# A change to a kernel

A Trainium2 kernel in raw Bass. Each change is traced through the code before it is run; then its result is given, and at the end why.

## The inputs

From the reference program:

~~~python
D_MODEL = 1024
BATCH = 1
SEQ = 512
DEPTH = 1
DEC_BATCH = 8
DEC_SEQ = 8
PAST_LEN = 4096
PAGE_SIZE = 128
N_HEADS = 8
HEAD_K = D_MODEL // N_HEADS
HEAD_V = D_MODEL // N_HEADS
QK_WIDTH = N_HEADS * HEAD_K
V_WIDTH = N_HEADS * HEAD_V
QKV_WIDTH = 2 * QK_WIDTH + V_WIDTH
SHORT_CONV = 4
CHUNK = 64
CONF_WIDTH = D_MODEL
CONF_KERNEL = 31
D_FF = 4 * D_MODEL
EPS = 1e-6
IN_WIDTH = QKV_WIDTH + 2 * N_HEADS + V_WIDTH + 2 * CONF_WIDTH + 2 * D_MODEL
kernel_name = 'hybrid_gdn_conformer_step'
_drawn_inputs = setup_inputs
def setup_inputs(seed: int = 0) -> dict:
    key = jax.random.key(seed)
    ks = jax.random.split(key, 24)
    nrm = jax.random.normal
    x_prompt = nrm(ks[0], (BATCH, SEQ, D_MODEL), jnp.float32)
    x_sample = nrm(ks[1], (DEC_BATCH, DEC_SEQ, D_MODEL), jnp.float32)
    state_delta = nrm(ks[2], (DEPTH, DEC_BATCH, N_HEADS, HEAD_K, HEAD_V), jnp.float32) * HEAD_K ** -0.5
    state_qkv_conv = nrm(ks[3], (DEPTH, DEC_BATCH, SHORT_CONV - 1, QKV_WIDTH), jnp.float32)
    state_conf_conv = nrm(ks[4], (DEPTH, DEC_BATCH, CONF_KERNEL - 1, CONF_WIDTH), jnp.float32)
    w_in = nrm(ks[5], (DEPTH, D_MODEL, IN_WIDTH), jnp.float32) * D_MODEL ** -0.5
    conv_qkv_w = nrm(ks[6], (DEPTH, SHORT_CONV, QKV_WIDTH), jnp.float32) * SHORT_CONV ** -0.5
    a_log = jnp.log(jax.random.uniform(ks[7], (DEPTH, N_HEADS), jnp.float32, 1.0, 16.0))
    dt = jnp.exp(jax.random.uniform(ks[8], (DEPTH, N_HEADS), jnp.float32, np.log(1e-3), np.log(1e-1)))
    dt_bias = dt + jnp.log(-jnp.expm1(-dt))
    delta_norm_g = 1.0 + 0.1 * nrm(ks[9], (DEPTH, HEAD_V), jnp.float32)
    conf_dw_w = nrm(ks[10], (DEPTH, CONF_KERNEL, CONF_WIDTH), jnp.float32) * CONF_KERNEL ** -0.5
    conf_dw_b = 0.02 * nrm(ks[11], (DEPTH, CONF_WIDTH), jnp.float32)
    conf_ln_g = 1.0 + 0.1 * nrm(ks[12], (DEPTH, CONF_WIDTH), jnp.float32)
    conf_ln_b = 0.02 * nrm(ks[13], (DEPTH, CONF_WIDTH), jnp.float32)
    w_out = nrm(ks[14], (DEPTH, D_MODEL, D_MODEL), jnp.float32) * D_MODEL ** -0.5
    g_pre_mix = 1.0 + 0.1 * nrm(ks[15], (DEPTH, D_MODEL), jnp.float32)
    g_post_mix = 1.0 + 0.1 * nrm(ks[16], (DEPTH, D_MODEL), jnp.float32)
    g_pre_ffn = 1.0 + 0.1 * nrm(ks[17], (DEPTH, D_MODEL), jnp.float32)
    g_post_ffn = 1.0 + 0.1 * nrm(ks[18], (DEPTH, D_MODEL), jnp.float32)
    w_up = nrm(ks[19], (DEPTH, D_MODEL, D_FF), jnp.float32) * D_MODEL ** -0.5
    w_down = nrm(ks[20], (DEPTH, D_FF, D_MODEL), jnp.float32) * D_FF ** -0.5
    return {'x_prompt': x_prompt, 'x_sample': x_sample,
            'state_delta': state_delta, 'state_qkv_conv': state_qkv_conv,
            'state_conf_conv': state_conf_conv,
            'w_in': w_in, 'conv_qkv_w': conv_qkv_w, 'a_log': a_log, 'dt_bias': dt_bias,
            'delta_norm_g': delta_norm_g, 'conf_dw_w': conf_dw_w, 'conf_dw_b': conf_dw_b,
            'conf_ln_g': conf_ln_g, 'conf_ln_b': conf_ln_b, 'w_out': w_out,
            'g_pre_mix': g_pre_mix, 'g_post_mix': g_post_mix, 'g_pre_ffn': g_pre_ffn,
            'g_post_ffn': g_post_ffn, 'w_up': w_up, 'w_down': w_down}
def setup_inputs(seed=0):
    import zlib
    import numpy as np
    out = dict(_drawn_inputs(seed))
    spreads = {}
    factors = {'conf_ln_b': 5.136}
    for name, (base, spread) in spreads.items():
        noise = np.random.default_rng([zlib.crc32(name.encode()), seed]).standard_normal(out[name].shape)
        drawn = base * np.exp(spread * noise) if base else spread * noise
        out[name] = jnp.asarray(drawn.astype(out[name].dtype))
    for name, factor in factors.items():
        out[name] = (out[name] * factor).astype(out[name].dtype)
    return out
~~~

## The kernel

This version passes the check below. Parts that the changes do not touch are left out, as marked.

~~~python
from contextlib import ExitStack
import numpy as np
import concourse.bass as bass
import concourse.mybir as mybir
F32 = mybir.dt.float32
F32R = mybir.dt.float32r
BF16 = mybir.dt.bfloat16
ACT = mybir.ActivationFunctionType
ALU = mybir.AluOpType
P = 128
HP = P // 2
D = 1024
H = 8
KB = D // P
SEQ = 512
NS, LS = 8, 8
SMP = NS * LS
TOK = SEQ + SMP
HALF = TOK // 2
TILES = SEQ // P
QK_TAPS, CF_TAPS = 4, 31
EXT = SEQ + QK_TAPS - 1
EXS = LS + QK_TAPS - 1
# ... lines 24 to 33 left out
LEVELS = 7
# ... lines 35 to 41 stand in the diff
PASS_MM = 6 * KB
# ... lines 43 to 66 left out
PARAMS = ["pre_mix", "post_mix", "pre_ffn", "post_ffn", "ln_g", "ln_b", "delta_g"]
TAPW = 3 * QK_TAPS + CF_TAPS + 1
HALO = 3 * NS * (QK_TAPS - 1) + NS * (CF_TAPS - 1)
def build(nc, x_t, w_all, w_log, log_par, consts, params, taps, halos, s_in,
          y_out, s_prompt, s_sample, qkv_rows, conf_rows):
    with ExitStack() as ctx:
        def sb(name, width, dt=F32):
            return ctx.enter_context(nc.sbuf_tensor(name, [P, width], dt))
        def sem(name):
            return ctx.enter_context(nc.semaphore(name))
# ... lines 77 to 88 left out
        x_r = sb("x_r", SEQ, F32R)
        t_r, u_r = sb("t_r", SEQ, F32R), sb("u_r", SEQ, F32R)
        work = sb("work", sum(w for _, w in names))
        at, v, starts = 0, {}, {}
# ... lines 93 to 95 left out
        xt = nc.alloc_sbuf_tensor_at("xt", [P, KB, TOK], F32, offset=work_at)
# ... lines 97 to 101 left out
        def blocks(name, dt=F32):
            return ctx.enter_context(nc.sbuf_tensor(name, [P, KB, TOK], dt))
        in_at = -(-nc.sbuf_base // 32) * 32
        in_hi, in_lo = blocks("in_hi", F32R), blocks("in_lo", F32R)
# ... lines 106 to 112 left out
        p_hi = nc.alloc_sbuf_tensor_at("p_hi", [P, KB, TOK], F32R, offset=conf_at)
        p_lo = nc.alloc_sbuf_tensor_at("p_lo", [P, KB, TOK], F32R, offset=gate_at)
        raw = ctx.enter_context(nc.sbuf_tensor("raw", [P, RING, KB, P], F32))
        w_hi = ctx.enter_context(nc.sbuf_tensor("w_hi", [P, 3, KB, P], F32R))
        w_lo = ctx.enter_context(nc.sbuf_tensor("w_lo", [P, 3, KB, P], F32R))
        cst, masks = sb("cst", WIDE), sb("masks", CONSTS - WIDE, BF16)
        par = sb("par", len(PARAMS) * KB)
        tap = sb("tap", KB * TAPW)
# ... lines 121 to 126 stand in the diff
        q_rows, c_rows = sb("q_rows", 3 * 27), sb("c_rows", 9 * (CF_TAPS - 1))
        csum = sb("csum", TOK)
        q_sq = sb("q_sq", TOK)
# ... lines 130 to 136 stand in the diff
        def lvl(l):
# ... lines 138 to 145 left out
        def quad(ap, i, j):
            return ap[hrows(i), 0:SEQ].rearrange("p (a b) -> p a b", a=TILES)[:, :, hrows(j)]
# ... lines 148 to 163 left out
        def job_ps(j2):
            return ps[:, 2 * j2:2 * j2 + 2, 0:HALF]
        def g(i):
            return ps[:, 4 + i, :]
        def g2(i):
            return ps[:, 4 + i:6 + i, 0:HALF]
        def two(ap):
            return ap.rearrange("p (a b) -> p a b", a=2)
# ... lines 172 to 179 left out
        def wide(nm, first=0):
# ... lines 181 to 187 left out
        def acc4():
            return ps[:, 3]
        def half_ps(h):
            return ps[:, h, 0:HALF]
        def dense_ps(n, j, h):
            return half_ps(2 + h if last(n) and j == 8 else 4 + h if first(n) and j == 2 else h)
        def windows(ap, first, width, a, n, taps):
            v_ = ap[:, first + a * width:first + a * width + 1]
            return bass.AP(v_.tensor, v_.offset, [v_.ap[0], [width, n], [1, LS], [1, taps]])
        def products(i):
            at_ = (i % 2) * SMP * QK_TAPS
            return v["c31"][:, at_:at_ + SMP * QK_TAPS].rearrange("p (s a t) -> p s a t", s=NS, a=LS)
# ... lines 200 to 207 left out
        def seqs(ap, first, width, start, n):
            return ap[:, first:first + NS * width].rearrange("p (s t) -> p s t", s=NS)[
                :, :, start:start + n]
        EXTS = (v["extq"], v["extk"], v["extv"])
        CONV = (v["qc"], v["kc"], v["vc"])
        G, GAM, EGAM, KOF, BETA, NEXT = range(6)
# ... lines 214 to 217 left out
        log_landed, halo_landed, ss_landed = sem("log_landed"), sem("halo_landed"), sem("ss_landed")
# ... lines 219 to 221 left out
        w_high, w_low, job_done = sem("w_high"), sem("w_low"), sem("job_done")
        act_read = sem("act_read")
        dve_read = sem("dve_read")
        in_ready = sem("in_ready")
        par_landed, raw_high, raw_ready = sem("par_landed"), sem("raw_high"), sem("raw_ready")
        w_low_first, quad_sums, pair_read = sem("w_low_first"), sem("quad_sums"), sem("pair_read")
        wlog_ready, log_raw, log_scaled = sem("wlog_ready"), sem("log_raw"), sem("log_scaled")
        squares, sums, scale = sem("squares"), sem("sums"), sem("scale")
        x_scaled, high_ready = sem("x_scaled"), sem("high_ready")
        log_ps, log_zero, log_act, log_dve = sem("log_ps"), sem("log_zero"), sem("log_act"), sem("log_dve")
        cum_ps, cols_ready = sem("cum_ps"), sem("cols_ready")
        gext_ready, halo_used = sem("gext_ready"), sem("halo_used")
        conv4, conv4_done, act_conv = sem("conv4"), sem("conv4_done"), sem("act_conv")
        conv31, conv31_s, conv31_p, conv31_done, conf_ready, csum_done = sem("conv31"), sem("conv31_s"), sem("conv31_p"), sem("conv31_done"), sem("conf_ready"), sem("csum_done")
# ... lines 236 to 240 left out
        conv4_prod = sem("conv4_prod")
# ... lines 242 to 264 left out
        def last(n):
            return isinstance(n, int) and n == H
        def first(n):
            return isinstance(n, int) and n == 0
        def n_is(n, i):
            return isinstance(n, int) and n == i
        def jobs(n):
            return FIRST if first(n) else LAST if last(n) else MIDDLE
        def base(n):
            return 0 if first(n) else PER * n - 2
        def spread(n):
            return FIRST_AT if first(n) else LAST_AT if last(n) else MIDDLE_AT
        def half_slot(n, j, h):
            if first(n) and j == 2:
# ... lines 279 to 284 stand in the diff
            return RAW_SLOT[0 if first(n) else 1][j]
# ... lines 286 to 293 left out
        def w_buf(n, j):
            return W_BUF[0 if first(n) else 2 if last(n) else 1][j]
# ... lines 296 to 311 left out
        def half_of(ap, h):
            return ap[:, h * HALF:(h + 1) * HALF]
# ... lines 314 to 442 left out
        def _(pe):
# ... lines 444 to 462 left out
            def dense(n, s):
                done = sum(spread(n)[:s])
                for i in range(done, done + spread(n)[s]):
# ... lines 466 to 469 left out
                    k, p3 = divmod(r, 3)
                    at, w = base(n) + j, w_buf(n, j)
# ... lines 472 to 478 stand in the diff
                            pe.wait_ge(act_read, 2 * at - 3 + h)
                        else:
                            pe.wait_ge(act_read, 2 if first(n) and j == 3 else 2 * at - 1 + h)
                    a, b = ((w_hi, in_hi), (w_lo, in_hi), (w_hi, in_lo))[p3]
                    t = mm(dense_ps(n, j, h), a[:, w, k], b[:, k, h * HALF:(h + 1) * HALF],
# ... lines 484 to 501 stand in the diff
                    r = mm(dst, a[:, k], half_of(b[:, k], h), start=k == 0 and p3 == 0,
                           stop=k == KB - 1 and p3 == 2)
# ... lines 504 to 506 left out
            def ones_sum(dst, src, start=True, stop=True):
                for h in range(2):
                    r = mm(dst[:, h], con("ones"), src[:, h * HALF:(h + 1) * HALF],
                           start=start, stop=stop)
# ... lines 511 to 524 stand in the diff
                            t = ones_sum(g2(0), o_a[:, 4 * q], q == 0, q == 1)
# ... lines 526 to 546 stand in the diff
                    r = mm(g(2)[0:SMP, 64 * i + 32:64 * i + 40], con(b, SMP), cols[0:SMP, 32:40],
                           start=True, stop=True)
                r.then_inc(cum_ps, 1)
# ... lines 550 to 554 left out
            def phase(n):
                gdn, proj = not first(n), not last(n)
                for s in range(32):
                    if first(n) and s in (12, 16):
                        raw_job((s - 12) // 4)
# ... lines 560 to 567 stand in the diff
                    if s == 0:
# ... lines 569 to 678 left out
                        r = mm(g(1)[:, 0:P], tile(u_all, c), tile(v["vt"], c), start=True,
                               stop=c == 0)
# ... lines 681 to 718 left out
                    if last(n) and s == 13:
                        pe.wait_ge(csum_done, H + 1)
                        ones_sum(job_ps(1), csum).then_inc(mu_ps, 1)
                    if last(n) and s == 20:
                        pe.wait_ge(xc_ready, KB)
                        for k in range(0, KB, 2):
# ... lines 725 to 730 stand in the diff
                phase(n)
# ... lines 732 to 825 left out
        def splits(n, s):
# ... lines 827 to 842 left out
            if last(n) and s in (24, 28):
# ... lines 844 to 850 stand in the diff
                    return j, kind
            return (1, CB) if first(n) and s == 20 else (None, None)
# ... lines 853 to 858 left out
        def _(act):
# ... lines 860 to 862 left out
            def proj_split(n, j):
                act.wait_ge(raw_landed[raw_slot(n, j)], landed(n, j))
                if first(n):
                    if j in (2, 4):
                        act.wait_ge(job_done, j)
                else:
                    act.wait_ge(job_done, 2 * (base(n) + j - w_back(n, j) + 1))
                nc.scalar.copy(w_hi[:, w_buf(n, j)], raw[:, raw_slot(n, j)]).then_inc(w_high, 1)
# ... lines 871 to 889 left out
            for k in range(KB):
                if k % 2 == 0:
                    act.wait_ge(x_landed[k // 2], 16)
                A(p_hi[:, k], xt[:, k], ACT.Copy, scale=pcol("pre_mix", k)).then_inc(raw_high, 1)
                if k == 1:
                    proj_split(0, 0)
# ... lines 896 to 901 stand in the diff
            act.wait_ge(sums, 1)
# ... lines 903 to 925 stand in the diff
                A(sc[:, 80:120], sc[:, 40:80], ACT.Exp, scale=-1.0).then_inc(log_act, 1)
# ... lines 927 to 942 stand in the diff
            def half_read(n, pos, j, h):
                src, at = dense_ps(n, pos, h), slice(h * HALF, (h + 1) * HALF)
                if j == Z:
                    A(v["zs"][:, at], src, ACT.Silu).then_inc(act_read, 1)
# ... lines 947 to 967 left out
            def chunk_u(n, c):
                act.wait_ge(u_ps, TILES * n - 3 + c)
                A(tile(v["u"], c), g(1)[:, 0:P], ACT.Copy,
                  scale=hc[:, 5 * BETA + c:5 * BETA + c + 1]).then_inc(u_ready, 1)
            def samples_u(n):
                act.wait_ge(us_ps, n)
                A(smw(v["u"]), g(1)[0:SMP, P:2 * P], ACT.Copy,
                  scale=hc[0:SMP, 5 * BETA + 4:5 * BETA + 5]).then_inc(us_ready, 1)
            def phase(n):
                gdn = not first(n)
                for s in range(33):
# ... lines 979 to 985 stand in the diff
                        if j == CB:
                            act.wait_ge(zs_ready, n)
                        if j >= Q and gdn:
# ... lines 989 to 995 stand in the diff
                        A(v["eg"][:, 0:SEQ], g(1), ACT.Exp)
# ... lines 997 to 1020 stand in the diff
# ... lines 1021 to 1225 left out
        def _(dve):
            ve = nc.vector
            def tt(out, a, b, op):
                return ve.tensor_tensor(out, a, b, op)
# ... lines 1230 to 1239 left out
            def split_first(j):
                dve.wait_ge(w_high, j + 1)
                w = w_buf(0, j)
                tt(w_lo[:, w], raw[:, raw_slot(0, j)], w_hi[:, w].bitcast(F32), ALU.subtract).then_inc(w_low_first, 1)
            dve.wait_ge(par_landed, 16)
            for k in range(KB):
                dve.wait_ge(raw_high, k + 1)
                stt(p_lo[:, k], xt[:, k], pcol("pre_mix", k), p_hi[:, k].bitcast(F32),
                    ALU.mult, ALU.subtract).then_inc(raw_ready, 1)
# ... lines 1249 to 1263 stand in the diff
            ve.memset(sma("db"), 0.0)
            for ap in (sma("dm"), sma("qk"), wide("u", SEQ), v["gks"], v["hms"]):
                ve.memset(padding(ap), 0.0)
# ... lines 1267 to 1272 stand in the diff
                    tt(o_a[:, k], xt[:, k], inv, ALU.mult).then_inc(x_scaled, 1)
                if k:
# ... lines 1275 to 1304 stand in the diff
                dve.wait_ge(cum_ps, 1)
                ve.tensor_copy(cols[:, 40:80], g(2)[:, 0:40]).then_inc(log_dve, 1)
# ... lines 1307 to 1319 left out
            def conf_samples(h, half):
                n_ = NS // 2
                at = SEQ + half * n_ * LS
                dve.wait_ge(conv31_p, 2 * h + half + 1)
# ... lines 1324 to 1351 stand in the diff
                dve.wait_ge(ss_decayed, n)
                tt(v["ss"], v["ss"], ps[:, 4:6, :].rearrange("p a b -> p (a b)"),
                   ALU.add).then_inc(ss_ready, 1)
            def head(n, s):
# ... lines 1356 to 1365 stand in the diff
                    tt(pr(v["gk"]), g4(0), hcol(EGAM), ALU.mult)
# ... lines 1367 to 1445 left out
                if s == 31 and not last(n):
# ... lines 1447 to 1449 left out
                    tt(v["db"], o, v["at"], ALU.mult).then_inc(o_scaled, 1)
# ... lines 1451 to 1462 stand in the diff
                if gdn and s in rest:
                    t = CF_TAPS - sum(rest.values()) + sum(rest[x] for x in rest if x < s)
                    conf_taps(n - 1, t, t + rest[s])
# ... lines 1466 to 1479 stand in the diff
                        dve.wait_ge(taps_landed, 16)
                    if first(n):
# ... lines 1482 to 1494 stand in the diff
                    qkv_conv(n, i, 2 * half, 2 * half + 2)
            def head_cols(n):
                if isinstance(n, int):
                    src = cols[:].rearrange("p (a h) -> p a h", h=H)[:, :, n - 1:n]
                else:
                    src = cols[:].rearrange("p (a h) -> p a h", h=H)[:, :, bass.ds(n - 1, 1)]
                dve.wait_ge(cols_ready, 2)
                dve.wait_ge(next_ready, 1)
                ve.tensor_copy(hc[:].unsqueeze(2), src).then_inc(hc_ready, 1)
            def phase(n):
                gdn = not first(n)
# ... lines 1506 to 1517 stand in the diff
                        tt(cols[:, 200:240], cols[:, 200:240], g(2)[:, P:P + 40], ALU.mult).then_inc(next_ready, 1)
# ... lines 1519 to 1529 left out
                    if last(n) and 22 <= s < 26:
                        for k in (2 * s - 44, 2 * s - 43):
                            if k == 0:
                                dve.wait_ge(ln_scale, 2)
                            tt(two(conf[:, k]), two(conf[:, k]), job_ps(1), ALU.mult).then_inc(ln_scaled, 1)
# ... lines 1535 to 1542 stand in the diff
                            tt(conf[:, k], conf[:, k], gate[:, k], ALU.mult).then_inc(b_gated, 1)
# ... lines 1544 to 1551 stand in the diff
            with dve.Fori(2, H) as n:
# ... lines 1553 to 1683 left out
        def _(pool):
            gp = nc.gpsimd
            def tt(out, a, b, op):
                return gp.tensor_tensor(out, a, b, op)
            def proj_split(n, j):
                pool.wait_ge(w_high, base(n) + j + 1)
                w = w_buf(n, j)
                tt(w_lo[:, w], raw[:, raw_slot(n, j)], w_hi[:, w].bitcast(F32), ALU.subtract).then_inc(w_low, 1)
# ... lines 1692 to 1695 left out
            def gate_b(h):
                k = KB - 1
                pool.wait_ge(b_silu, k + 1)
                pool.wait_ge(act_read, 2 * (base(H) + 2 + k) + 1 + h)
                c_ = half_of(conf[:, k], h)
# ... lines 1701 to 1706 stand in the diff
            def level(n, l):
# ... lines 1708 to 1714 left out
                    r = gp.tensor_copy(pair2(cr, 0), quad(v["at"], 0, 1))
# ... lines 1716 to 1720 left out
            def phase(n):
                gdn, proj = not first(n), not last(n)
                if gdn:
# ... lines 1724 to 1727 left out
                    tt(v["hms"][0:SMP], con("below", SMP)[:, 0:SMP], hcol_s(NEXT, SMP), ALU.mult).then_inc(hm_ready, 1)
                for s in range(33):
# ... lines 1730 to 1737 stand in the diff
                        tt(v["zs"], v["zs"], v["sig"], ALU.mult).then_inc(zs_ready, 1)
                    if proj and s == (20 if first(n) else 2):
# ... lines 1740 to 1768 left out
                    if j is not None and j >= Q:
# ... lines 1770 to 1775 left out
                        gp.tensor_copy(q_rows[:, 27 * i + 3:27 * i + 27].rearrange("p (s t) -> p s t", s=NS),
                                       seqs(EXTS[i], EXT, EXS, LS, 3)).then_inc(qrows_ready, 1)
                        pool.wait_ge(taps_cur, 2 * n + 1)
# ... lines 1779 to 1788 stand in the diff
                        else:
                            src = conf[:, bass.ds(n - 1, 1)].rearrange("p a b -> p (a b)")
                        pool.wait_ge(csum_done, n)
# ... lines 1792 to 1886 left out
    def put(nm, value, at=0):
# ... lines 1888 to 1945 left out
    par = np.zeros((P, len(PARAMS), KB), np.float32)
# ... lines 1947 to 1981 left out
~~~

## The check

Each version is built for the chip and then run in the instruction-level simulator with its race detector on. The run must end, and the outputs must be finite and agree with the reference within bounds. A version can fail by a data race, a semaphore race, a deadlock, NaN or inf, wrong values, a read of memory that it has not written, or a refusal by the build. The simulator fills memory that was never written with NaN and refuses most reads of bytes that still belong to an earlier tile.

## Change 1, to the kernel above

~~~diff
--- before.py
+++ after.py
@@ -35,7 +35,7 @@
 STEPS = LEVELS + 1
 LEVELS_S = 3
 Z, GA, GB, CA, CB, Q, K, V = range(8)
-FIRST = {0: CA, 1: CB, 2: Q, 3: K, 4: V}
+FIRST = {0: CA, 1: CB, 2: K, 3: Q, 4: V}
 MIDDLE = {0: Q, 1: K, 2: V, 3: CA, 4: CB, 5: Z, 6: GA}
 LAST = {0: Z, 1: GA, 2: GB, 3: GB, 4: GB, 5: GB, 6: GB, 7: GB, 8: GB, 9: GB}
 PER = len(MIDDLE)
@@ -121,6 +121,7 @@
         halo = sb("halo", HALO)
         lpar = sb("lpar", 2 * H)
         wlog = sb("wlog", KB * 2 * H)
+        wl_r = sb("wl_r", KB * 4 * H, F32R)
         cols = sb("cols", 6 * 5 * H)
         hc = sb("hc", 30)
         qt, ct = sb("qt", 3 * QK_TAPS), sb("ct", CF_TAPS + 1)
@@ -130,7 +131,9 @@
         ps = ctx.enter_context(nc.psum_tensor("ps", [P, 8, 512], F32))
         mask_at = sum(w for _, w in names[:[nm for nm, _ in names].index("u")])
         mask_in = work[:, mask_at:mask_at + CONSTS - WIDE]
-        inv, log_rows = v["zs"], v["vt"][0:2 * H, 0:TOK]
+        inv, log_rows = v["zs"], v["vt"][0:4 * H, 0:TOK]
+        wl_r3 = wl_r[:].rearrange("p (k c) -> p k c", k=KB)
+        wlog3 = wlog[:].rearrange("p (k c) -> p k c", k=KB)
         def con(nm, rows=P):
             a, b = OFF[nm]
             return cst[0:rows, a:b] if b <= WIDE else masks[0:rows, a - WIDE:b - WIDE]
@@ -279,6 +282,8 @@
                 return 20
             at = PASS_MM * (j - 3 if first(n) else j) + PASS_MM // 2 * (h + 1)
             return next(s for s in range(32) if sum(spread(n)[:s + 1]) >= at)
+        def turn(n, i):
+            return (1, 0, 2)[i] if first(n) else i
         def kind_at(n, kind):
             return next(j for j, k in jobs(n).items() if k == kind)
         def raw_slot(n, j):
@@ -472,7 +477,10 @@
                     if r == 0:
                         if h == 0:
                             pe.wait_ge(w_high, at + 1)
-                            pe.wait_ge(w_low, at + 1)
+                            if first(n):
+                                pe.wait_ge(w_low_first, j)
+                            else:
+                                pe.wait_ge(w_low, at + 1)
                         if last(n) and j == 8:
                             pe.wait_ge(ln_scaled, KB)
                         elif last(n) and j == 9:
@@ -484,18 +492,6 @@
                            start=r == 0, stop=r == PASS_MM // 2 - 1)
                     if r == PASS_MM // 2 - 1:
                         t.then_inc(job_done, 1)
-            def both_halves():
-                pe.wait_ge(w_high, 3)
-                pe.wait_ge(w_low, 3)
-                for k in range(KB):
-                    pe.wait_ge(in_ready, k + 1)
-                    for p3, (a, b) in enumerate(((w_hi, in_hi), (w_lo, in_hi), (w_hi, in_lo))):
-                        for h in range(2):
-                            r = mm(dense_ps(0, 2, h), a[:, w_buf(0, 2), k], b[:, k, h * HALF:(h + 1) * HALF],
-                                   start=k == 0 and p3 == 0, stop=k == KB - 1 and p3 == 2)
-                    if k == 4:
-                        log_transposes()
-                r.then_inc(job_done, 2)
             def half_mm(dst, m, off, h, k):
                 u, l_ = weight(m, off)
                 for p3, (a, b) in enumerate(((u, in_hi), (l_, in_hi), (u, in_lo))):
@@ -511,14 +507,20 @@
                 return r
             def raw_job(j):
                 pe.wait_ge(w_high, j + 1)
-                pe.wait_ge(w_low_first, j + 1)
+                if j == 2:
+                    pe.wait_ge(w_low, 3)
+                    pe.wait_ge(scale, 1)
+                else:
+                    pe.wait_ge(w_low_first, j + 1)
                 for k in range(KB):
                     pe.wait_ge(raw_ready, k + 1)
                     for p3, (a, b) in enumerate(((w_hi, p_hi), (w_lo, p_hi), (w_hi, p_lo))):
                         for h in range(2):
                             r = mm(ps[:, 2 * j + h, 0:HALF], a[:, w_buf(0, j), k], b[:, k, h * HALF:(h + 1) * HALF],
                                    start=k == 0 and p3 == 0, stop=k == KB - 1 and p3 == 2)
-                    if j == 1 and k == 1:
+                    if j == 2 and k == 3:
+                        log_transposes()
+                    if j == 1 and k == 4:
                         pe.wait_ge(consts_landed, 16)
                         for q in range(2):
                             pe.wait_ge(quad_sums, q + 1)
@@ -526,21 +528,22 @@
                         t.then_inc(sums, 1)
                 r.then_inc(job_done, 2)
             def logits():
-                pe.wait_ge(wlog_ready, 1)
+                pe.wait_ge(wlog_ready, 2)
                 for h in range(2):
                     for k in range(KB):
-                        r = mm(g2(2)[0:2 * H, h], wlog[:, 16 * k:16 * k + 16], xt[:, k, h * HALF:(h + 1) * HALF],
-                               start=k == 0, stop=k == KB - 1)
+                        for b in (p_hi, p_lo):
+                            r = mm(g2(2)[0:4 * H, h], wl_r[:, 32 * k:32 * k + 32], half_of(b[:, k], h),
+                                   start=k == 0 and b is p_hi, stop=k == KB - 1 and b is p_lo)
                 r.then_inc(log_raw, 1)
             def log_transposes():
                 pe.wait_ge(log_zero, 1)
                 for t in range(5):
                     n = P if t < TILES else SMP
-                    r = nc.tensor.transpose(g(3)[0:n, 16 * t:16 * t + 16], log_rows[:, P * t:P * t + n],
-                                            con("ident", 2 * H)[:, 0:2 * H])
+                    r = nc.tensor.transpose(g(3)[0:n, 32 * t:32 * t + 32], log_rows[:, P * t:P * t + n],
+                                            con("ident", 4 * H)[:, 0:4 * H])
                 r.then_inc(log_ps, 1)
             def decay_sums():
-                pe.wait_ge(log_dve, 4)
+                pe.wait_ge(log_dve, 6)
                 mm(g(2)[:, P:P + 40], cst[:, 0:P], cols[:, 160:200], start=True, stop=True)
                 for i, (a, b) in enumerate((("tri", "tri_s"), ("suf", "suf_s"))):
                     mm(g(2)[:, 64 * i:64 * i + 32], con(a), cols[:, 0:32], start=True, stop=True)
@@ -560,8 +563,8 @@
                     dense(n, s)
                     if first(n) and s == 19:
                         logits()
-                        both_halves()
-                    if first(n) and s == 25:
+                        raw_job(2)
+                    if first(n) and s == 28:
                         decay_sums()
                     if not gdn:
                         continue
@@ -725,6 +728,9 @@
                             pe.wait_ge(xc_pair, k // 2 + 1)
                             r = ones_sum(job_ps(1), xc_squares(k), k == 0, k == KB - 2)
                         r.then_inc(var_ps, 1)
+            pe.wait_ge(csum_done, 1)
+            for _ in range(5):
+                mm(g(3), csum[:, 0:P], csum[:, 0:SEQ], start=True, stop=True)
             phase(0)
             phase(1)
             with pe.Fori(2, H) as n:
@@ -844,7 +850,7 @@
                 out += [(8, ("out", off)) for off in ((0, 1) if s == 24 else (2,))]
             return out
         def conv_slots(n, d):
-            return (24 + d, 28 + d, 32) if first(n) else (6 + d, 11 + d, 15 + d)
+            return 6 + d, 11 + d, 15 + d
         def evac(n, s):
             for j, kind in jobs(n).items():
                 if not (first(n) and j < 2) and half_slot(n, j, 1) + 1 == s:
@@ -896,6 +902,9 @@
             proj_split(0, 1)
             for k in range(4):
                 A(o_a[:, 2 * k:2 * k + 2], xt[:, 2 * k:2 * k + 2], ACT.Square).then_inc(squares, 1)
+                if k == 0:
+                    act.wait_ge(log_landed, 32)
+                    nc.scalar.copy(wl_r3[:, :, 0:2 * H], wlog3).then_inc(wlog_ready, 1)
             proj_split(0, 2)
             proj_split(0, 3)
             act.wait_ge(consts_landed, 16)
@@ -903,23 +912,22 @@
             A(two(inv), g2(0), ACT.Ln, scale=1.0 / D, bias=con("eps")).then_inc(scale, 1)
             act.wait_ge(scale, 1)
             A(inv, inv, ACT.Exp, scale=-0.5).then_inc(scale, 1)
+            proj_split(0, 4)
             for k in range(KB):
                 act.wait_ge(x_scaled, k + 1)
                 A(in_hi[:, k], o_a[:, k], ACT.Copy, scale=pcol("pre_mix", k)).then_inc(high_ready, 1)
                 if k == 3:
                     act.wait_ge(pair_read, 1)
                     act.sem_inc(act_read, 2)
-            proj_split(0, 4)
-            act.wait_ge(pair_read, 2)
-            A(v["sig"], v["sig"], ACT.Sigmoid).then_inc(act_read, 2)
             def logits():
-                sc = v["um"][:, 200:440]
-                lp = g(3)[:, 0:80].rearrange("p (t c) -> p t c", t=5)
-                act.wait_ge(log_landed, 32)
-                act.wait_ge(log_dve, 1)
+                sc = v["um"][:, 200:520]
+                lp = sc[:, 240:320].rearrange("p (t c) -> p t c", t=5)
+                act.wait_ge(log_dve, 3)
                 A(cols[:, 160:200].rearrange("p (t h) -> p t h", t=5), lp[:, :, 0:H],
                   ACT.Sigmoid).then_inc(log_act, 1)
                 A(sc[:, 40:80], sc[:, 0:40], ACT.Abs).then_inc(log_act, 1)
+                act.wait_ge(pair_read, 2)
+                A(v["sig"], v["sig"], ACT.Sigmoid).then_inc(act_read, 2)
                 log_exp()
                 A(sc[:, 160:168], lpar[:, H:2 * H], ACT.Exp)
                 act.wait_ge(log_act, 2)
@@ -927,16 +935,17 @@
                 act.wait_ge(log_act, 3)
                 A(sc[:, 120:160], sc[:, 80:120], ACT.Ln, bias=1.0).then_inc(log_act, 1)
             def decay_exps():
-                act.wait_ge(log_dve, 5)
+                act.wait_ge(log_dve, 6)
                 A(cols[:, 200:240], cols[:, 0:40], ACT.Exp).then_inc(next_exp, 1)
+                act.wait_ge(cum_ps, 1)
                 A(cols[:, 80:120], g(2)[:, 0:40], ACT.Exp).then_inc(cols_ready, 1)
                 A(cols[:, 120:160], g(2)[:, 64:104], ACT.Exp).then_inc(cols_ready, 1)
             def conv_silu(n, i):
-                act.wait_ge(conv4_done, 3 * n + i + 1)
+                act.wait_ge(conv4_done, 3 * n + turn(n, i) + 1)
                 A(CONV[i][:, 0:SEQ], acc4(), ACT.Silu)
                 A(CONV[i][:, SEQ:TOK], CONV[i][:, SEQ:TOK], ACT.Silu).then_inc(act_conv, 1)
             def square_k(n):
-                act.wait_ge(act_conv, 3 * n + 2)
+                act.wait_ge(act_conv, 3 * n + turn(n, 1) + 1)
                 A(v["vt"][:, 0:TOK], v["kc"], ACT.Square).then_inc(k_sq, 1)
             def square_q():
                 A(q_sq[:], v["qc"], ACT.Square, scale=P * EPS ** 0.5)
@@ -979,7 +988,7 @@
                     if first(n):
                         casts(n, s)
                     pos, j = evac_first(n, s)
-                    if pos is not None and not (last(n) and pos == 7):
+                    if pos is not None and not (last(n) and pos == 7) and not (first(n) and pos == 2):
                         act.wait_ge(job_done, 2 * (base(n) + pos) + 1)
                         if j == GA:
                             act.wait_ge(zs_ready if last(n) else gext_ready, n if last(n) else n + 1)
@@ -989,7 +998,10 @@
                             act.wait_ge(qrows_ready, 3 * n - 2 + j - Q)
                         half_read(n, pos, j, 0)
                     pos, j = evac(n, s)
-                    if pos is not None and not (first(n) and j == CB) and not (last(n) and pos in (7, 9)):
+                    if first(n) and pos == 2:
+                        act.wait_ge(pair_read, 3)
+                        act.sem_inc(act_read, 2)
+                    elif pos is not None and not (first(n) and j == CB) and not (last(n) and pos in (7, 9)):
                         act.wait_ge(job_done, 2 * (base(n) + pos) + 2)
                         half_read(n, pos, j, 1)
                     if gdn and s == 4:
@@ -997,24 +1009,26 @@
                         A(sm(v["eg"], P), g(3)[:, 0:SMP], ACT.Exp).then_inc(eg_ready, 1)
                     if not first(n):
                         casts(n, s)
-                    if not last(n) and s in conv_slots(n, 2)[not first(n):2 if first(n) else 3]:
+                    if first(n) and s == 26:
+                        decay_exps()
+                        conv_silu(n, 1)
+                        square_k(n)
+                    if first(n) and s == 28:
+                        conv_silu(n, 0)
+                        square_q()
+                    if not first(n) and not last(n) and s in conv_slots(n, 2)[1:]:
                         conv_silu(n, conv_slots(n, 2).index(s))
                     if n_is(n, 1) and s == 1:
                         conv_silu(0, 2)
                     if first(n) and s == 20:
                         logits()
-                    if first(n) and s == 27:
-                        decay_exps()
-                    if gdn and s == (11 if last(n) else 23 if n_is(n, 1) else 19):
+                    if gdn and s == (11 if last(n) else 23):
                         act.wait_ge(conv31_done, n)
                         dst = conf[:, n - 1] if isinstance(n, int) else \
                             conf[:, bass.ds(n - 1, 1)].rearrange("p a b -> p (a b)")
                         A(dst[:, 0:SEQ], acc31(), ACT.Identity, bias=ct[:, CF_TAPS:CF_TAPS + 1])
                         A(dst[:, SEQ:TOK], v["c31"][:, SEQ:TOK], ACT.Identity,
                           bias=ct[:, CF_TAPS:CF_TAPS + 1]).then_inc(conf_ready, 1)
-                    if first(n) and s == 31:
-                        square_k(n)
-                        square_q()
                     if last(n) and s == 14:
                         act.wait_ge(mu_ps, 1)
                         A(job_ps(1), job_ps(1), ACT.Copy, scale=1.0 / D).then_inc(mu_ready, 1)
@@ -1249,15 +1263,17 @@
                 if k == 1:
                     split_first(0)
             split_first(1)
-            dve.wait_ge(log_landed, 32)
-            wl = wlog[:].rearrange("p (k c) -> p k c", k=KB)
-            tt(wl, wl, par[:, 0:KB].unsqueeze(2).to_broadcast([P, KB, 2 * H]), ALU.mult).then_inc(wlog_ready, 1)
             for k in range(0, KB, 2):
                 dve.wait_ge(squares, k // 2 + 1)
                 tt(o_a[:, k], o_a[:, k], o_a[:, k + 1], ALU.add).then_inc(pair_sums, 1)
+                if k == 0:
+                    dve.wait_ge(wlog_ready, 1)
+                    tt(wl_r3[:, :, 2 * H:4 * H], wlog3, wl_r3[:, :, 0:2 * H].bitcast(F32),
+                       ALU.subtract).then_inc(wlog_ready, 1)
                 if k % 4:
                     dve.wait_ge(pair_sums, k // 2 + 1)
                     tt(o_a[:, k - 2], o_a[:, k - 2], o_a[:, k], ALU.add).then_inc(quad_sums, 1)
+            split_first(3)
             dve.wait_ge(masks_landed, 16)
             ve.tensor_copy(masks[:], mask_in).then_inc(pads_ready, 1)
             dve.wait_ge(pads_ready, 1)
@@ -1267,6 +1283,18 @@
             for nm in ("us", "cs0", "cs1"):
                 ve.memset(wide(nm), 0.0)
             ve.memset(padding(v["vts"]), 0.0).then_inc(pads_ready, 1)
+            def logits():
+                sc = v["um"][:, 200:520]
+                lp = g(3)[:, 0:160].rearrange("p (t i c) -> p t i c", t=5, i=2)
+                both_ = sc[:, 240:320].rearrange("p (t c) -> p t c", t=5)
+                dve.wait_ge(log_ps, 1)
+                ve.tensor_copy(both_, lp[:, :, 0]).then_inc(log_dve, 1)
+                dve.wait_ge(log_dve, 1)
+                tt(both_, both_, lp[:, :, 1], ALU.add).then_inc(log_dve, 1)
+                dve.wait_ge(log_dve, 2)
+                tt(sc[:, 0:40].rearrange("p (t h) -> p t h", t=5), both_[:, :, H:2 * H],
+                   lpar[:, 0:H].unsqueeze(1).to_broadcast([P, 5, H]), ALU.add).then_inc(log_dve, 1)
+            dve.wait_ge(log_landed, 32)
             dve.wait_ge(scale, 2)
             for k in range(KB + 1):
                 if k < KB:
@@ -1275,30 +1303,35 @@
                     dve.wait_ge(high_ready, k)
                     stt(in_lo[:, k - 1], o_a[:, k - 1], pcol("pre_mix", k - 1),
                         in_hi[:, k - 1].bitcast(F32), ALU.mult, ALU.subtract).then_inc(in_ready, 1)
-                if k in (3, KB):
-                    j, dst = (0, v["c4"]) if k == 3 else (1, v["sig"])
-                    dve.wait_ge(job_done, 2 * j + 2)
-                    tt(two(dst), job_ps(j), two(inv), ALU.mult).then_inc(pair_read, 1)
-                if k == 4:
+                if k == 0:
+                    dve.wait_ge(job_done, 2)
+                    tt(two(v["c4"]), job_ps(0), two(inv), ALU.mult).then_inc(pair_read, 1)
+                if k == 3:
                     dve.wait_ge(log_raw, 1)
-                    tt(two(log_rows), g2(2)[0:2 * H], two(inv[0:2 * H]), ALU.mult).then_inc(log_scaled, 1)
+                    tt(two(log_rows), g2(2)[0:4 * H], two(inv[0:4 * H]), ALU.mult).then_inc(log_scaled, 1)
                     dve.wait_ge(log_scaled, 1)
-                    ve.memset(g(3)[:, 0:80], 0.0)
+                    ve.memset(g(3)[:, 0:160], 0.0)
                     ve.memset(g(2)[:, 0:128], 0.0).then_inc(log_zero, 1)
-            def logits():
-                sc = v["um"][:, 200:440]
-                r3 = lambda ap: ap.rearrange("p (t h) -> p t h", t=5)
-                dve.wait_ge(log_ps, 1)
-                lp = g(3)[:, 0:80].rearrange("p (t c) -> p t c", t=5)
-                tt(r3(sc[:, 0:40]), lp[:, :, H:2 * H], lpar[:, 0:H].unsqueeze(1).to_broadcast([P, 5, H]),
-                   ALU.add).then_inc(log_dve, 1)
+                if k == 5:
+                    logits()
+            dve.wait_ge(job_done, 4)
+            tt(two(v["sig"]), job_ps(1), two(inv), ALU.mult).then_inc(pair_read, 1)
+            split_first(4)
+            def raw_k():
+                e = EXTS[1]
+                dve.wait_ge(job_done, 6)
+                tt(e[:, 3:3 + HALF], dense_ps(0, 2, 0), inv[:, 0:HALF], ALU.mult)
+                tt(e[:, 3 + HALF:EXT], dense_ps(0, 2, 1)[:, 0:SEQ - HALF], inv[:, HALF:SEQ], ALU.mult)
+                tt(seqs(e, EXT, EXS, 3, LS), dense_ps(0, 2, 1)[:, SEQ - HALF:HALF].rearrange("p (s t) -> p s t", s=NS),
+                   inv[:, SEQ:TOK].rearrange("p (s t) -> p s t", s=NS), ALU.mult).then_inc(pair_read, 1)
+            raw_k()
             def log_decay():
                 sc = v["um"][:, 200:440]
                 r3 = lambda ap: ap.rearrange("p (t h) -> p t h", t=5)
                 dve.wait_ge(log_act, 4)
-                dve.wait_ge(log_dve, 1)
+                dve.wait_ge(log_dve, 3)
                 stt(sc[:, 200:240], sc[:, 0:40], 0.0, sc[:, 120:160], ALU.max, ALU.add).then_inc(log_dve, 1)
-                dve.wait_ge(log_dve, 2)
+                dve.wait_ge(log_dve, 4)
                 stt(r3(cols[:, 0:40]), r3(sc[:, 200:240]), -1.0,
                     sc[:, 160:168].unsqueeze(1).to_broadcast([P, 5, H]), ALU.mult, ALU.mult).then_inc(log_dve, 2)
             def decay_copy():
@@ -1324,28 +1357,32 @@
                 ve.tensor_reduce(v["c31"][:, at:at + n_ * LS].rearrange("p (s a) -> p s a", s=n_), conf_products(),
                                  mybir.AxisListType.X, ALU.add).then_inc(conv31_s, 1)
             def qkv_conv(n, i, a, b):
-                e, out = EXTS[i], acc4()
+                e, out, at = EXTS[i], acc4(), turn(n, i)
                 if a == 0:
-                    dve.wait_ge(act_read, 2 * (base(n) + kind_at(n, Q + i) + 1))
+                    if first(n) and at == 0:
+                        dve.wait_ge(pair_read, 3)
+                    else:
+                        dve.wait_ge(act_read, 2 * (base(n) + kind_at(n, Q + i) + 1))
                     dve.wait_ge(halo_used, 4 * n + 1 + i)
-                if a == 0 and i == 0:
-                    dve.wait_ge(gext_ready, n + 1 if first(n) else n)
+                if a == 0 and at == 0:
+                    if not first(n):
+                        dve.wait_ge(gext_ready, n)
                 elif a == 0:
-                    dve.wait_ge(act_conv, 3 * n + i)
+                    dve.wait_ge(act_conv, 3 * n + at)
                 for t in range(a, b):
                     w = qt[:, QK_TAPS * i + t:QK_TAPS * i + t + 1]
                     if t == 0:
                         ve.tensor_scalar(out, e[:, 0:SEQ], w, None, ALU.mult).then_inc(conv4, 1)
                         continue
-                    dve.wait_ge(conv4, 15 * n + 5 * i + t)
+                    dve.wait_ge(conv4, 15 * n + 5 * at + t)
                     stt(out, e[:, t:t + SEQ], w, out, ALU.mult, ALU.add).then_inc(conv4, 1)
                 if b == QK_TAPS:
                     if i == 0 and not first(n):
                         dve.wait_ge(qd_ready, n)
-                    dve.wait_ge(conv4_prod, 3 * n + i + 1)
-                    ve.tensor_reduce(CONV[i][:, SEQ:TOK].rearrange("p (s a) -> p s a", s=NS), products(i),
+                    dve.wait_ge(conv4_prod, 3 * n + at + 1)
+                    ve.tensor_reduce(CONV[i][:, SEQ:TOK].rearrange("p (s a) -> p s a", s=NS), products(at),
                                      mybir.AxisListType.X, ALU.add).then_inc(conv4, 1)
-                    dve.wait_ge(conv4, 15 * n + 5 * i + 5)
+                    dve.wait_ge(conv4, 15 * n + 5 * at + 5)
                     dve.sem_inc(conv4_done, 1)
             def sample_state(n):
                 dve.wait_ge(ss_ps, n)
@@ -1356,10 +1393,6 @@
                 if s == 0:
                     dve.wait_ge(k_scale, 2 * n)
                     tt(two(v["kn"]), two(v["kc"]), g2(0), ALU.mult).then_inc(k_ready, 1)
-                if s == 1 and n_is(n, 1):
-                    for ap in (x_r, u_r):
-                        ve.memset(quad(ap, 0, 1).bitcast(F32), 0.0)
-                        ve.memset(quad(ap, 1, 0).bitcast(F32), 0.0)
                 if s == 2:
                     dve.wait_ge(kv_tr, 2 * n - 1)
                     dve.wait_ge(hc_ready, n)
@@ -1451,12 +1484,11 @@
                     dve.wait_ge(o_scaled, n)
                     dve.wait_ge(zs_ready, n + 1)
                     stt(o, v["db"], pcol("delta_g", 0), v["zs"], ALU.mult, ALU.mult).then_inc(head_out, 1)
-            early = {1: 3, 2: 1, 3: 3, 8: 2}
-            early_8 = {1: 3, 2: 2, 6: 2, 8: 2}
-            late = {22: 2, 23: 2, 24: 4, 25: 2, 26: 2, 27: 2, 28: 2, 29: 1, 30: 3, 31: 2}
-            late_1 = {24: 4, 25: 2, 26: 3, 27: 2, 28: 3, 29: 2, 30: 4, 31: 2}
-            late_0 = {21: 3, 22: 2, 25: 2, 26: 1, 27: 1, 29: 1, 30: 1, 31: 1}
-            early_1 = {1: 3, 2: 1, 3: 3, 8: 2, 10: 1, 12: 1, 16: 1, 18: 1, 19: 2, 20: 2, 21: 2}
+            early = {1: 3, 2: 1, 3: 3, 8: 2, 17: 1, 19: 1, 20: 1, 21: 1}
+            early_8 = {1: 3, 2: 2, 6: 2, 7: 2, 8: 4}
+            late = {24: 2, 25: 2, 26: 3, 27: 2, 28: 3, 29: 1, 30: 3, 31: 2}
+            late_0 = {30: 2, 31: 1}
+            early_1 = {1: 3, 2: 1, 3: 3, 5: 1, 6: 2, 8: 2, 10: 1, 12: 1, 14: 1, 16: 2, 17: 1, 18: 2, 19: 2, 20: 3, 21: 3}
             def convolutions(n, s):
                 gdn, proj = not first(n), not last(n)
                 rest = early_8 if last(n) else early_1 if n_is(n, 1) else early
@@ -1466,14 +1498,14 @@
                 samples = (3, 6) if last(n) else (14, 18)
                 if gdn and s in samples:
                     conf_samples(n - 1, samples.index(s))
-                if gdn and s == (10 if last(n) else 21 if n_is(n, 1) else 18):
+                if gdn and s == (10 if last(n) else 21):
                     dve.wait_ge(conv31, 31 * n)
                     dve.wait_ge(conv31_s, 2 * n)
                     dve.sem_inc(conv31_done, 1)
                 if gdn and proj and s == 4:
                     ve.tensor_copy(qt[:], tap_of(n)[:, 0:3 * QK_TAPS]).then_inc(taps_cur, 1)
                     dve.wait_ge(taps_cur, 2 * n + 1)
-                if proj and s == (20 if first(n) else 23 if n_is(n, 1) else 21):
+                if proj and s == (20 if first(n) else 23):
                     if gdn:
                         dve.wait_ge(conf_ready, n)
                     else:
@@ -1482,13 +1514,18 @@
                         ve.tensor_copy(qt[:], tap_of(n)[:, 0:3 * QK_TAPS]).then_inc(taps_cur, 1)
                     ve.tensor_copy(ct[:], tap_of(n)[:, 3 * QK_TAPS:TAPW]).then_inc(taps_cur, 1)
                     dve.wait_ge(taps_cur, 2 * n + 2)
+                if proj and s == (30 if first(n) else 23):
                     dve.wait_ge(gext_ready, n + 1)
-                own = late_0 if first(n) else late_1 if n_is(n, 1) else late
+                own = late_0 if first(n) else late
                 if proj and s in own:
                     t = sum(own[x] for x in own if x < s)
                     conf_taps(n, t, t + own[s])
-                if first(n) and s in (24, 28):
-                    qkv_conv(n, (s - 24) // 4, 0, QK_TAPS)
+                if first(n) and s == 20:
+                    qkv_conv(n, 1, 0, 2)
+                    log_decay()
+                    qkv_conv(n, 1, 2, QK_TAPS)
+                if first(n) and s == 24:
+                    qkv_conv(n, 0, 0, QK_TAPS)
                 halves = (4, 7, 10, 12, 14, 16)
                 if gdn and proj and s in halves:
                     i, half = divmod(halves.index(s), 2)
@@ -1506,12 +1543,8 @@
                 if gdn and not n_is(n, 1):
                     head_cols(n)
                 for s in range(32):
-                    if first(n) and s == 20:
-                        logits()
                     if not gdn:
                         convolutions(n, s)
-                    if first(n) and s == 22:
-                        log_decay()
                     if first(n) and s == 29:
                         dve.wait_ge(next_exp, 1)
                         dve.wait_ge(cols_ready, 2)
@@ -1535,8 +1568,8 @@
                     if gdn:
                         head(n, s)
                         convolutions(n, s)
-                    if last(n) and s in (25, 26, 27, 29, 30):
-                        ks = {25: (0, 1), 26: (2,), 27: (3, 4), 29: (5,), 30: (6,)}[s]
+                    if last(n) and s in (25, 26, 27, 30):
+                        ks = {25: (0, 1), 26: (2,), 27: (3, 4), 30: (5, 6)}[s]
                         for k in ks:
                             dve.wait_ge(b_silu, k + 1)
                             dve.wait_ge(act_read, 2 * (base(H) + 2 + k) + 2)
@@ -1544,8 +1577,10 @@
                         for k in ks:
                             dve.wait_ge(b_gated, k + 1)
                             tt(conf[:, k], conf[:, k], o_a[:, k], ALU.add).then_inc(mixed, 1)
+                    if first(n) and s == 29:
+                        dve.wait_ge(log_dve, 7)
+                        head_cols(1)
                 if first(n):
-                    head_cols(1)
                     qkv_conv(n, 2, 0, QK_TAPS)
             phase(0)
             phase(1)
@@ -1701,6 +1736,7 @@
                 tt(c_, c_, half_of(gate[:, k], h), ALU.mult).then_inc(b_gated_p, 1)
             pool.wait_ge(w_low_first, 2)
             pool.sem_inc(w_low, 2)
+            pool.wait_ge(quad_sums, 2)
             proj_split(0, 2)
             def bc(ap):
                 return ap.unsqueeze(1).to_broadcast([P, TILES, P])
@@ -1730,8 +1766,15 @@
                     for m, off in splits(n, s):
                         if isinstance(off, tuple):
                             split(8, off[1])
+                        elif first(n) and s < 23:
+                            pool.wait_ge(w_low_first, off)
+                            pool.sem_inc(w_low, 1)
                         else:
                             proj_split(m, off)
+                    if first(n) and s == 23:
+                        pool.wait_ge(x_scaled, KB)
+                        for ap in (x_r, u_r):
+                            gp.memset(ap[:].bitcast(F32), 0.0)
                     pos, j = evac(n, s)
                     if j == GA:
                         pool.wait_ge(act_read, 2 * (base(n) + pos) + 2)
@@ -1779,10 +1822,10 @@
                         pool.wait_ge(halo_used, 4 * n + 1 + i)
                         if not first(n) or i == 2:
                             pool.wait_ge(conv4_done, 3 * n + i - 1)
-                        tt(products(i), windows(EXTS[i], EXT, EXS, 0, NS, QK_TAPS),
+                        tt(products(turn(n, i)), windows(EXTS[i], EXT, EXS, 0, NS, QK_TAPS),
                            qt[:, QK_TAPS * i:QK_TAPS * i + QK_TAPS].unsqueeze(1).unsqueeze(1).to_broadcast(
                                [P, NS, LS, QK_TAPS]), ALU.mult).then_inc(conv4_prod, 1)
-                    if gdn and s == (12 if last(n) else 23 if n_is(n, 1) else 20):
+                    if gdn and s == (12 if last(n) else 23):
                         pool.wait_ge(conf_ready, n)
                         if isinstance(n, int):
                             src = conf[:, n - 1]
~~~

### Trace

1. Hunks in order.
 - `FIRST`: K becomes job 2, Q job 3.
 - New SBUF `wl_r` (F32R, 1 KiB a partition).
 - `log_rows` grows to 32 rows; `turn` is added.
 - PE: `w_low_first` waits, `both_halves` removed, `raw_job(2)` on banks 4 and 5, logits from `p_hi`/`p_lo`, 32-column transposes, `log_dve` waits renumbered, five warm-up matmuls into bank 7.
 - ACT: `wl_r` copy, sigmoid of `sig` moved, `decay_exps` waits changed, conv/square calls moved to s 26 and 28.
 - DVE: low part of `wl_r`, `split_first(3)` and `split_first(4)`, new `logits`, `raw_k`, conv turns, tap schedules, `head_cols(1)` moved.
 - Pool: waits, memset of `x_r`/`u_r`, `products(turn)`.

2. Weight splits. DVE runs `split_first` for 0, 1, 3, 4, so `w_low_first` reads 1, 2, 3, 4. `pe.wait_ge(w_low_first, j)` with j=3 wants 3 and with j=4 wants 4; both match. Pool's `pool.wait_ge(w_low_first, off)` with `pool.sem_inc(w_low, 1)` continues from 3 after `proj_split(0, 2)`. Job 4's low write follows DVE's `dve.wait_ge(job_done, 4)`, so job 1 has finished with its buffer. This closes.

3. Logits arithmetic. `p_hi + p_lo` is x·pre_mix, and `wl_r` holds the high part of `wlog` in columns 0:16 and the low part in 16:32 of each k. The 32 output rows are transposed to 32 columns, and `lp[:, :, 0]` plus `lp[:, :, 1]` adds the parts. Each DVE instruction there has one PSUM tensor operand. `wlog_ready` is 1 from ACT, then 2 from DVE, which waited for 1; PE waits for 2. Dropping the old scaling of `wlog` by par is right because `p_hi` already carries it. The width of `um` is left out, so `v["um"][:, 200:520]` cannot be checked, nor whether `um` overlaps `xt`, whose blocks 6 and 7 are still unread at k=5.

4. Semaphore `log_dve`. New `logits` gives 1, 2, 3; `log_decay` gives 4 and then 6; the copy in `decay_copy` gives 7. PE waits for 6, ACT for 3 and 6, DVE for 1 to 4 and 7. All counts match.

5. Banks. `raw_job(2)` writes banks 4 and 5, which held the sums; `pe.wait_ge(scale, 1)` follows ACT's Ln read. `raw_k` reads them after `job_done` 6. Job 3 reuses banks 0 and 1 after `act_read` 2, which follows `pair_read` 1. Bank 7 is written by the warm-up, then logits, then zeroed by DVE after `log_raw`, then transposed into after `log_zero`. The initial write of `csum` is left out; PE waits for `csum_done` 1.

6. Does ACT's `g(2)[:, 0:40]` read meet DVE's read in `decay_copy`? ACT no longer waits for that copy; both wait for `cum_ps`. The Trainium skill's PSUM page says reads by ScalarE and VectorE of one bank and quadrant collide. The call of `decay_copy` is left out. If it stands after DVE's s=24, DVE has already passed `dve.wait_ge(act_conv, 3 * n + at)` with value 1 in `qkv_conv(n, 0, ...)`. That increment comes from ACT's `conv_silu(n, 1)`, issued behind `decay_exps` on a queue the skill calls strict FIFO. Placement after s=24 would rule out a meeting; the printed lines do not settle it.

7. Stalls in phase 0. ACT at s=26 waits for `cum_ps`, which PE raises at s=28 after `log_dve` 6 from DVE's s=20. `log_decay` needs `log_act` 4 from ACT's s=20, and ACT's logits need `log_dve` 3 from before the phase. PE's job 4 needs `act_read` 7 and 8, from ACT's reads of job 3; the exact slots depend on `FIRST_AT`, left out. With 96 matmuls spread over s 20 to 31 the reads would fall by s=26, and evacuation stands ahead of `decay_exps` in the step. No cycle appears.

8. Conv order. K has turn 1→0, Q 0→1, V 2. `conv4` waits are 5·at+t: K 1 to 3 and 5, Q 6 to 8 and 10. `conv4_prod` wants 1, then 2; Pool visits K at position 2 and Q at position 3. V reuses product buffer 0 after `conv4_done` 1, K's. Before DVE reads extk it waits for `pair_read` 3, its own `raw_k` writes: the code guards same-engine reads of fresh data. The `raw_k` column ranges are 288, 224 and 64, the whole of TOK.

9. Tap totals. Phase 0 does 2+1=3 and `early_1` sums to 28, giving 31. `late` sums to 18 and `early` to 13, giving 31; `early_8` sums to 13. These close.

10. ACT squares. At s=26: `conv_silu(n, 1)` then `square_k(n)`, whose `act.wait_ge(act_conv, 3 * n + turn(n, 1) + 1)` is `act_conv >= 1`, K's own completion. At s=28: `conv_silu(n, 0)` then `square_q()`. The silu pair writes `CONV[0]`, which is `v["qc"]`, and its second instruction raises `act_conv` to 2. `square_q` is one line, `A(q_sq[:], v["qc"], ACT.Square, ...)`, with no wait in it or before it. Is `act_conv` 2 waited for elsewhere on ACT first? Before the change both squares stood at s=31 and `square_k` waited for 3·0+2 = 2, covering Q and K. Now `square_k` ran two steps before `square_q` and waited for 1 only. In middle phases turn(n, 1)+1 is still 2, so they keep the cover.

11. Does ACT's queue order close that read? FIFO issue is not completion. The Trainium skill's VectorE page measures stale same-engine reads with no semaphore and gives a ScalarE accumulator case too; AWS's compiler also wants a semaphore there. This kernel guards such reads elsewhere, as in `act.wait_ge(scale, 1)` ahead of the in-place Exp on `inv`. The body of helper `A` is left out, but explicit waits around its calls speak against it adding one. The read therefore follows the write of the same bytes, back to back, with nothing ordering them.

12. Remaining places. Pool's memset of `x_r`/`u_r` waits for `x_scaled` KB. `qrows_ready` 1 now means K's rows, yet Q's conv waited for Pool's later product, so extq's reuse in phase 1 is covered by that chain. `head_cols(1)` waits for 7, `cols_ready` and `next_ready`.

13. Weighing. The certain fault is the unguarded read of `v["qc"]` in `square_q()` at s=28 of phase 0, present on every schedule. The shared read of bank 6 and the width of `um` stay possible only. The forecast is a data race reported on `qc` between the silu writes and the square.

Verdict before the run: it fails with a data race (chance of passing: 14 in 100).

### Result

The version failed with a semaphore race.

~~~text
SemaphoreRace: SP (I-88) waits for semaphore $120 w_low >= 3, which can be met by Pool (I-8775) (incremented it to 3) and also by Pool (I-8777) (incremented it to 4): on hardware the wait may pass after either.
~~~

## Trying a fix

SP's `w_low >= 3` can be met by either of two Pool increments. The one to 3 is likely the completion of the subtract in `proj_split(0, 2)`, after `pool.sem_inc(w_low, 2)`. The one to 4 is the new `pool.sem_inc(w_low, 1)`. Before it stands only `pool.wait_ge(w_low_first, off)`, which follows DVE's splits 0, 1 and 3, not Pool's subtract. The sequencer can therefore add 1 while the subtract still runs, so a count of 3 need not mean job 2 is split. PE's `pe.wait_ge(w_low, 3)` is exposed too. Pool has to wait for its earlier count before each bare increment; this mends every waiter. Separately, step 10's unguarded `square_q()` needs `act_conv` 2. Other printed bare increments follow counted completions.

~~~diff
--- before.py
+++ after.py
@@ -1016,4 +1016,5 @@
                     if first(n) and s == 28:
                         conv_silu(n, 0)
+                        act.wait_ge(act_conv, 2)
                         square_q()
                     if not first(n) and not last(n) and s in conv_slots(n, 2)[1:]:
@@ -1769,4 +1770,5 @@
                         elif first(n) and s < 23:
                             pool.wait_ge(w_low_first, off)
+                            pool.wait_ge(w_low, off)
                             pool.sem_inc(w_low, 1)
                         else:
~~~

Pool's increment to 4 now follows the completion that makes 3, and the one to 5 follows 4, provided the left-out `splits` gives 3 and then 4. Neither new wait needs anything later on its own queue: `w_low` comes from earlier Pool work, and `act_conv` 2 from the silu just issued. Remaining risks are faults the first message hid, such as the width of `um`, the moved memset of `x_r` and `u_r`, or phase 0's other reordered counts. Chance of passing: 66 in 100.

The patched version failed with a data race.

~~~text
RaceCondition: Single-core race (core 0)
READ(in_hi) without proper synchronization with prior op WRITE(in_hi) which is Activation instruction #24, but this READ is only synchronized with Activation instructions through #23.
Prior Instruction I-5868 : ACT Activation wait:S[x_scaled]>=4 out=[dt.float32r@in_hi_set+1728:[[4608, 128], [1, 576]]] in=[dt.float32@o_a_set+1728:[[4608, 128], [1, 576]], 0, dt.float32@par_set+3:[[56, 128], [1, 1]], 0] func=ActivationFunctionType.Copy  update:S[high_ready]++1
Current Instruction I-679 :  PE Matmult out=[dt.float32@ps_set:[[4096, 128], [1, 288]]] in=[dt.float32r@in_hi_set+1728:[[4608, 128], [1, 288]], dt.float32r@w_hi_set+1408:[[3072, 128], [1, 128]]] start_tensor_calc=False stop_tensor_calc=False tile_size=(128, 128) tile_position=(0, 0) 
  F
~~~

### A second try, on top of the first

The first try's fault is gone; another that it hid now shows. The message names I-679, a PE matmul reading `in_hi` at offset 1728, which is 3 times 576, so block k = 3. I-5868 is ACT's write of that block, `A(in_hi[:, k], ...)`, raising `high_ready`. PE is known to follow ACT only through instruction #23. The change removed `both_halves`, whose `pe.wait_ge(in_ready, k + 1)` covered every block before `dense` ran. `raw_job(2)` waits for `raw_ready` instead, since it reads `p_hi` and `p_lo`. Job 3, the first reader of `in_hi` and `in_lo`, now waits only for weights and `act_read` 2, which ACT's `sem_inc` may raise before its k = 3 copy completes. PE has to wait for `in_ready` k + 1 at each block of job 3's first half; that covers its second half and job 4.

~~~diff
--- before.py
+++ after.py
@@ -488,4 +488,6 @@
                         else:
                             pe.wait_ge(act_read, 2 if first(n) and j == 3 else 2 * at - 1 + h)
+                    if first(n) and j == 3 and h == 0 and p3 == 0:
+                        pe.wait_ge(in_ready, k + 1)
                     a, b = ((w_hi, in_hi), (w_lo, in_hi), (w_hi, in_lo))[p3]
                     t = mm(dense_ps(n, j, h), a[:, w, k], b[:, k, h * HALF:(h + 1) * HALF],
~~~

DVE raises `in_ready` after writing `in_lo[k]`, having waited for ACT's `high_ready`, so one wait covers both operands. DVE's loop needs `log_raw` and `log_ps` from PE, which `logits` and `raw_job(2)` give before job 3, so no cycle is seen. What remains is a third fault behind this one: `um` or `c4` overlapping unread `xt` blocks, the moved memsets of `x_r` and `u_r`, or the earlier convolution reads. Chance of passing: 66 in 100.

The patched version passed the check.

The last run passed, and the patch cures the two reported faults. The earlier message did not return in the second run. The `act_conv` wait was never run alone, so it is not proven needed. That `splits` gives 3 and then 4 rested on left-out lines. The three added waits take back no part of the change. The patched version was not run on a chip.

## Why change 1 failed

The rule comes from the first message: for a wait for at least a count, an increment that the wait did not count but that could meet it in place of one that it counted must be ordered after the wait, or after the increments that the wait counted. `pool.wait_ge(w_low_first, off)` orders the bare increment behind DVE's splits only.

In the kernel before the change, jobs 3 and 4 were split on Pool by `proj_split`, each increment on a completing instruction of one FIFO queue, and `pool.sem_inc(w_low, 2)` stood before any split.

The second rule is that a reader on another engine needs a wait that can be met only after the write it reads has completed, directly or through a chain such as `high_ready` and then `in_ready`. A bare increment on `act_read` does not vouch for ACT's copy issued just before it.

A chip could be harmed: the Trainium skill's PSUM page says a semaphore operation on the sequencer can fire while the engine's earlier instruction is in flight. PE could then read an unfinished `w_lo` buffer (not run).

The trace in hindsight. Step 2 went wrong. It wrote that Pool's `pool.sem_inc(w_low, 1)` "continues from 3 after `proj_split(0, 2)`" and closed, taking queue position for completion. Step 11 applied exactly this distinction to ACT but not to Pool. Step 3 has a harmless slip: the third instruction of DVE's `logits`, which adds `lpar`, has no PSUM operand, so "at most one" is the true count.

The fault of steps 10 and 11 was not the one reported in either run. The first try already added `act.wait_ge(act_conv, 2)` before `square_q()`, so whether the checker would have named it is not run. The patched version keeps that wait.

No step visited what went with the removed `both_halves`: its `pe.wait_ge(in_ready, k + 1)`. Step 5 followed job 3's reuse of banks 0 and 1 but not its operands. The second run failed on exactly this, and the patched version has the wait for job 3.

To carry over. When a change puts a bare `sem_inc` on a semaphore that earlier compute instructions of the same engine raise on completion, check that it is ordered after those increments, for example by a wait of that engine for them, or after the waits that count them; queue position alone does not order it after their completion. When it removes a routine, list the waits that went with it and find which later reads leaned on them.
